# A change to a kernel

A Trainium2 kernel in raw Bass. Each change is traced through the code before it is run; then its result is given, and at the end why.

## The inputs

From the reference program:

~~~python
D_MODEL = 1024
BATCH = 1
SEQ = 512
DEPTH = 1
HEAD_DIM = 64
A_HEADS = D_MODEL // 128
B_HEADS = D_MODEL // 256
C_HEADS = D_MODEL // 256
A_DIM = A_HEADS * HEAD_DIM
B_DIM = B_HEADS * HEAD_DIM
C_DIM = C_HEADS * HEAD_DIM
D_MIX = A_DIM + B_DIM + C_DIM
IN_SPLITS = (A_DIM, A_DIM, A_DIM, A_HEADS, 2 * B_DIM, B_DIM, B_HEADS, B_HEADS, B_DIM, C_DIM, C_DIM, C_DIM, C_DIM)
IN_WIDTH = 3 * A_DIM + A_HEADS + 4 * B_DIM + 2 * B_HEADS + 4 * C_DIM
Q_BLOCK = 128
MLSTM_CHUNK = 64
HGRN_CHUNK = 16
MLSTM_CONV = 4
FFN_CONV = 3
D_FF = ((8 * D_MODEL // 3 + 255) // 256) * 256
EPS = 1e-6
ROPE_THETA = 10000.0
NORM_EPS = 1e-6
DIFF_HEADS = 4
DIFF_HEAD_DIM = 64
DIFF_V_DIM = 2 * DIFF_HEAD_DIM
DIFF_WIDTH = DIFF_HEADS * DIFF_V_DIM
DIFF_QK_COLS = DIFF_HEADS * 2 * DIFF_HEAD_DIM
MLA_HEADS = 4
MLA_NOPE = 128
MLA_ROPE = 64
MLA_V = 128
MLA_Q_RANK = 384
MLA_KV_RANK = 256
MLA_WIDTH = MLA_HEADS * MLA_V
IN_COLS = sum(SPLIT_SIZES)
_drawn_inputs = setup_inputs
def setup_inputs(seed=0):
    out = dict(first_inputs(seed))
    for name, value in second_inputs(seed + 1).items():
        if name != "x":
            out[name + "_2"] = value
    return out
def setup_inputs(seed=0):
    import zlib
    import numpy as np
    out = dict(_drawn_inputs(seed))
    spreads = {}
    factors = {'a_q_g': 5.184,
     'a_k_g': 5.099,
     'out_g': 4.174,
     'norm_ffn_g': 4.647,
     'ffn_conv_b': 4.396,
     'norm_in_2': 3.403,
     'diff_lambda_q1_2': 43.584,
     'diff_lambda_q2_2': 8.0,
     'diff_lambda_k2_2': 8.0,
     'diff_subln_2': 22.538,
     'mla_q_norm_2': 8.0,
     'mla_kv_norm_2': 8.0,
     'diff_lambda_k1_2': 8.0}
    for name, (base, spread) in spreads.items():
        noise = np.random.default_rng([zlib.crc32(name.encode()), seed]).standard_normal(out[name].shape)
        drawn = base * np.exp(spread * noise) if base else spread * noise
        out[name] = __import__('jax').numpy.asarray(drawn.astype(out[name].dtype))
    for name, factor in factors.items():
        out[name] = (out[name] * factor).astype(out[name].dtype)
    return out
~~~

## The kernel

This version passes the check below. Parts that the changes do not touch are left out, as marked.

~~~python
from contextlib import ExitStack
import numpy as np
import concourse.bass as bass
from concourse import mybir
F32 = mybir.dt.float32
F32R = mybir.dt.float32r
BF16 = mybir.dt.bfloat16
I32 = mybir.dt.int32
ACT = mybir.ActivationFunctionType
ALU = mybir.AluOpType
AX = mybir.AxisListType
P = 128
T = 512
NB = T // P
D = 1024
KD = D // P
HD = 64
AH, BH, CH = 8, 4, 4
# ... lines 19 to 22 left out
FHALF = (12, FT - 12)
# ... lines 24 to 30 left out
OFF_AQ, OFF_AK, OFF_AV, OFF_AF, OFF_BQK, OFF_BV, OFF_BI, OFF_BF, OFF_BO, OFF_CQ, OFF_CF, OFF_CI, OFF_CG, _ = (
# ... lines 32 to 35 left out
for _name, _n in [("g_ffn", 8), ("g_in2", 8), ("g_out", 8), ("b_aq", 4), ("b_ak", 4), ("b_bqk", 4),
                  ("b_bo", 2), ("b_cq", 2), ("b_cf", 2), ("b_cg", 2), ("g_cq2", 3), ("g_ckv", 2), ("lb", 2),
                  ("w_bconv", 16), ("g_sub", 1), ("g_aq", 1), ("g_ak", 1), ("b_gate", 1), ("w_fconv", 132),
                  ("b_fconv", 44)]:
# ... lines 40 to 42 left out
for _name, _n in [("ident", 128), ("ones", 128), ("blk", 128), ("neg", 128), ("tri", 128), ("chunk", 128),
                  ("rep", 128), ("win", 96), ("inchunk", 8), ("sel", 8), ("eps", 1), ("freq", 1), ("sign", 1), ("halfpi", 1)]:
# ... lines 45 to 50 left out
        at, n = CCOL[name]
# ... lines 52 to 69 left out
def two_blocks(nc, x_d, w_in_d, b_in_d, w_gate_d, w_out_d, w_up_d, w_down_d, pos_d, w_in2_d, lam_d, w_uq_d, w_ukv_d,
               w_pd_d, w_pm_d, w_out2_d, g_mix_d, g_fin_d, par_d, con_d, out_d):
    ctx = ExitStack()
    with ctx:
        base = 1152
        def sb(name, shape, dt, kib):
            return nc.alloc_sbuf_tensor_at(name, shape, dt, offset=base + int(round(kib * KIB)))
        def sem(name):
            return ctx.enter_context(nc.semaphore(name))
# ... lines 79 to 81 left out
        act_step, dve_step = (sem(n) for n in ("act_step", "dve_step"))
# ... lines 83 to 87 left out
        hg_a, hg_a_used, hg_q, hg_att_s, hg_kdT_mm, hg_kdT_s = (
            sem(n) for n in ("hg_a", "hg_a_used", "hg_q", "hg_att_s", "hg_kdT_mm", "hg_kdT_s"))
        hg_vx, hg_u_mm, hg_u_s, hg_scan, hg_rep_mm, hg_dm, hg_o_mm, hg_n, hg_done = (
            sem(n) for n in ("hg_vx", "hg_u_mm", "hg_u_s", "hg_scan", "hg_rep_mm", "hg_dm", "hg_o_mm", "hg_n", "hg_done"))
        nrm_sq, nrm_mm, nrm_rs, nrm_done, qk_done = (sem(n) for n in ("nrm_sq", "nrm_mm", "nrm_rs", "nrm_done", "qk_done"))
# ... lines 93 to 97 left out
        ya_var, ya_rs, ya_n, ya_hi, ys_hi, y_lo = (sem(n) for n in ("ya_var", "ya_rs", "ya_n", "ya_hi", "ys_hi", "y_lo"))
        n_sq, n_mm, n_rs, col_mm, n_hi, n_lo = (sem(n) for n in ("n_sq", "n_mm", "n_rs", "col_mm", "n_hi", "n_lo"))
        gate_on, gd_z, gm_z, gd_on, gm_on = (sem(n) for n in ("gate_on", "gd_z", "gm_z", "gd_on", "gm_on"))
        zp_zero, conv_g, conv_u, silu_ready, hidden, hid_hi, hid_lo = (
            sem(n) for n in ("zp_zero", "conv_g", "conv_u", "silu_ready", "hidden", "hid_hi", "hid_lo"))
        rot_ready, sin_ready, cos_ready, lam_s, lam_e, lam_done, rope_z, rope_done = (
            sem(n) for n in ("rot_ready", "sin_ready", "cos_ready", "lam_s", "lam_e", "lam_done", "rope_z", "rope_done"))
        dif_s_mm, dif_m, dif_e, dif_c, dif_t_mm, dif_pt, dif_v_mm, dif_o_free = (
# ... lines 106 to 113 stand in the diff
            sem(n) for n in ("ssf_ready", "xo_g", "f_var", "f_rs", "out_act", "out_dve", "out_done"))
        raw_in = [sem(f"raw_in{i}") for i in range(2)]
        tile_done = sem("tile_done")
        ring_free = [sem(f"ring_free{i}") for i in range(2)]
# ... lines 118 to 128 left out
        M = 104
# ... lines 130 to 188 left out
        sdg = sb("sdg", [P, 4, T], F32, M + 50)
# ... lines 190 to 193 left out
        kr = sb("kr", [P, T], F32, M + 96)
# ... lines 195 to 199 left out
        on2 = sb("on2", [P, 4, P], F32, M + 22)
        sq2 = sb("sq2", [P, 4, P], F32, M + 24)
# ... lines 202 to 210 stand in the diff
        latL = [sb(f"latL{i}", [P, T], F32R, M + (82, 84, 86, 88, 116)[i]) for i in range(5)]
        mH = sb("mH", [P, KD, T], F32R, M + 26)
        mL = sb("mL", [P, KD, T], F32R, M + 42)
# ... lines 214 to 222 left out
        bank = [ctx.enter_context(nc.psum_tensor(f"bank{i}", [P, T], F32)) for i in range(6)]
# ... lines 224 to 230 left out
        def sm(n):
            at = sm_at[0]
            sm_at[0] += n
            assert sm_at[0] <= 300
            return small[:, at:at + n]
# ... lines 236 to 239 left out
        gq8 = sm(1)
        colB = sm(32)
        denB, recB = sm(4), sm(4)
        msB, rsB = sm(16), sm(16)
# ... lines 244 to 250 stand in the diff
        nlam = sm(1)
        gsub = sm(1)
        ssf = sm(16)
        sst, rsf = sm(4), sm(4)
# ... lines 255 to 257 left out
        def chunk(name, *areas):
            parts, at = [], 0
            for sources in areas:
                if not isinstance(sources, list):
                    sources = [sources]
                nk, n = sources[0].shape[1], sum(src.shape[2] for src in sources)
# ... lines 264 to 271 left out
        def tile(name, of=None):
            tile_at[name] = len(tiles)
            tiles.append(name)
            if of is not None:
                last_use[chunk_of[of]] = len(tiles) - 1
# ... lines 277 to 287 left out
        def stage(*s):
            order.append(s)
# ... lines 290 to 307 left out
        for kind, at in (("a_q", OFF_AQ), ("a_k", OFF_AK), ("a_v", OFF_AV)):
# ... lines 309 to 311 left out
        def in_tile(kind, i, of):
            tile((kind, i), of)
            stage(kind, i)
# ... lines 315 to 333 left out
        in_tile("c_g", 0, "c_g")
        attend(2)
        stage("gate_math")
        in_tile("c_g", 1, "c_g")
# ... lines 338 to 413 stand in the diff
            tile(("wo_a", j), f"wo_a{j // 4}")
# ... lines 415 to 430 left out
        def down_half(half):
            k0, nk = half * FHALF[0], FHALF[half]
# ... lines 433 to 450 left out
        for kind, at in (("dq", OFF_DQ), ("dk", OFF_DK), ("dv", OFF_DV)):
# ... lines 452 to 459 left out
        for c in range(2):
            in2_chunk(f"dg{c}", [(OFF_DG + 256 * c, 256)])
# ... lines 462 to 508 stand in the diff
            chunk(f"pj{c}", k_pd[:, :, 256 * c:256 * c + 256], k_pm[:, :, 256 * c:256 * c + 256])
            for kind, of in (("gd", f"gd{c}"), ("gm", f"gm{c}"), ("pd", f"pj{c}"), ("pm", f"pj{c}")):
                for i in (2 * c, 2 * c + 1):
                    tile((kind, i), of)
# ... lines 513 to 520 left out
        def upto(name):
            return tile_at[name] + 1
        def bank_free(name):
            return ring_free[tile_at[name] % 2]
        def drains(name):
            return tile_at[name] // 2 + 1
        def at_ring(name):
            return ring[tile_at[name] % 2]
        def v3(ap, b):
            return ap.rearrange("p (a b) -> p a b", b=b)
# ... lines 531 to 537 left out
        def _(sp):
# ... lines 539 to 545 left out
            for c, (name, parts, n) in enumerate(chunks):
# ... lines 547 to 557 left out
                if c == 0:
                    for i, (at, w) in enumerate(((OFF_AV, 512), (OFF_BV, 256), (OFF_CI, 256))):
                        to = (0, 512, 768)[i]
# ... lines 561 to 583 left out
        def _(pe):
# ... lines 585 to 589 left out
            def product(out, pairs, last=True, before=None):
                for n, ((ah, al), (bh, bl)) in enumerate(pairs):
                    if before is not None:
                        before(n)
                    pe.matmul(out, ah, bh, start=(n == 0), stop=False)
                    pe.matmul(out, ah, bl, start=False, stop=False)
                    mm = pe.matmul(out, al, bh, start=False, stop=(last and n == len(pairs) - 1))
                return mm
# ... lines 598 to 602 left out
            def channels(name, of, col, acts, nk=KD, part=0, before=None, turn=0):
                out = open_bank(name)
                wh, wl = weights(of, part)
# ... lines 606 to 609 left out
            def tokens(name, of, i, acts):
                out = open_bank(name)
                wh, wl = weights(of)
# ... lines 613 to 619 left out
            for s in order:
# ... lines 621 to 647 left out
                elif kind == "hg_att":
# ... lines 649 to 651 left out
                    first = 0 if n == 0 else j
# ... lines 653 to 663 left out
                elif kind == "hg_rep":
                    p, hh = s[1:]
# ... lines 666 to 671 left out
                    pe.matmul(bank[2 + hh][:], cc("rep", slice(32 * hh, 32 * hh + LC)), attS[32 * hh:32 * hh + LC, p, :],
                              start=True, stop=True).then_inc(hg_rep_mm, 1)
                elif kind == "hg_u":
# ... lines 675 to 680 stand in the diff
                    for hh in range(2):
                        mm = pe.matmul(bank[4 + n % 2][64 * hh:64 * hh + 64, :], kdT[:, p, b, 64 * hh:64 * hh + 64],
                                       Vx[2 * (n % 2) + hh][:], start=True, stop=True)
# ... lines 684 to 789 left out
                elif kind == "wo_b":
# ... lines 791 to 795 left out
                    wh, wl = weights(f"wo_b{j // 4}")
                    col = P * (j % 4)
                    product(out[:], [((wh[:, k, col:col + P], wl[:, k, col:col + P]), (hH[:, 4 + k, :], hL[:, 4 + k, :])) for k in range(4)],
                            last=False)
# ... lines 800 to 820 left out
                elif kind in ("gate", "up"):
                    def first(k):
                        pe.wait_ge(n_lo, k + 1)
                    channels(s, f"{kind}{s[1] // 2}", P * (s[1] % 2), act, before=first if s == ("gate", 0) else None, turn=KD // 2)
# ... lines 825 to 835 stand in the diff
                    channels(s, f"{kind}{s[1] // 2}", P * (s[1] % 2), act, before=first if s == ("dq", 0) else None)
# ... lines 837 to 843 left out
                elif kind == "lat_norm":
# ... lines 845 to 848 left out
                        mm = pe.matmul(out[:], cc("ones"), latS[n][:], start=(n == which[0]), stop=(n == which[-1]))
# ... lines 850 to 857 stand in the diff
                        st = [(wh[:, k, :], wl[:, k, :]) for k in range(3)]
                    elif kind == "qr":
                        wh, wl = weights("uqr")
                        st = [(wh[:, k, P * i:P * i + P], wl[:, k, P * i:P * i + P]) for k in range(3)]
                    else:
                        wh, wl = weights("ukv")
                        st = [(wh[:, k, 256 * i:256 * i + P], wl[:, k, 256 * i:256 * i + P]) for k in range(2)]
                    first = 3 if kind == "kn" else 0
                    product(out[:], [(w, (latH[first + k][:], latL[first + k][:])) for k, w in enumerate(st)]).then_inc(tile_done, 1)
                elif kind == "mv":
                    b = s[1]
                    out = open_bank(s)
                    wh, wl = weights("ukv")
                    of = [w.rearrange("p k (h n) -> p k h n", h=4) for w in (wh, wl)]
# ... lines 872 to 896 left out
                elif kind in ("dif_v", "mla_v"):
# ... lines 898 to 901 left out
                    pt, o_free, v_mm = (dif_pt, dif_o_free, dif_v_mm) if name == "dif" else (mla_pt, mla_o_free, mla_v_mm)
                    pe.wait_ge(pt, u + 1)
                    if h == 0:
                        if qb >= 2:
                            pe.wait_ge(o_free, qb - 1)
                    if u == 0 and name == "dif":
                        pe.wait_ge(bank_free(("dv", 3)), drains(("dv", 3)))
# ... lines 909 to 911 left out
                    mm.then_inc(v_mm, 1)
# ... lines 913 to 919 stand in the diff
                elif kind == "mla_s":
                    u = s[1]
                    qb, h = mla[u]
                    n = (qb + 1) * P
                    r = slice(64 * (h % 2), 64 * (h % 2) + 64)
                    if u == 0:
                        for b in range(2, 4):
                            pe.wait_ge(bank_free(("mv", b)), drains(("mv", b)))
# ... lines 928 to 934 left out
                elif kind == "mla_t":
# ... lines 936 to 942 left out
                    mm.then_inc(mla_t_mm, 1)
                elif kind in ("pd", "pm"):
# ... lines 945 to 948 left out
                    channels(s, f"pj{i // 2}", P * (i % 2), (oH[:, at:at + 4, :], oL[:, at:at + 4, :]), nk=4, part=0 if kind == "pd" else 1)
                elif kind == "out":
# ... lines 951 to 963 stand in the diff
        @block.scalar
        def _(act):
            steps = [0]
# ... lines 967 to 973 stand in the diff
                    b = s[1]
# ... lines 975 to 978 left out
                    A(var_x[:, b:b + 1], ss_x[:, b:b + 1], ACT.Ln, bias=cc("eps"), scale=1.0 / D).then_inc(act_step, 1)
                    act.wait_ge(act_step, step())
                    A(rs_x[:, b:b + 1], var_x[:, b:b + 1], ACT.Exp, scale=-0.5).then_inc(x_rs, 1)
# ... lines 982 to 1002 left out
                elif kind == "b_o":
                    act.wait_ge(tile_done, upto(s))
                    A(bo[:, s[1], :], at_ring(s)[:], ACT.Sigmoid, bias=pc("b_bo", s[1])).then_inc(bank_free(s), 1)
                elif kind == "gates":
                    act.wait_ge(tile_done, upto(s))
                    A(gz[:], at_ring(s)[0:96, :], ACT.Identity, bias=pc("b_gate", r=slice(0, 96))).then_inc(bank_free(s), 1)
                elif kind == "gate_math":
                    act.wait_ge(bank_free(("gates", 0)), drains(("gates", 0)))
                    A(g1[:], gz[:], ACT.Abs).then_inc(act_step, 1)
                    act.wait_ge(act_step, step())
# ... lines 1013 to 1018 stand in the diff
                    i = s[1]
                    dst, b = {"b_qk": (bqk[:, i, 3:T + 3], "b_bqk"), "a_q": (qT[:, i, :], "b_aq"), "a_k": (kT[:, i, :], "b_ak")}[kind]
                    act.wait_ge(tile_done, upto(s))
# ... lines 1022 to 1031 left out
                elif kind == "hg_u":
                    p, b = s[1:]
                    n = HG["u", p, b]
                    act.wait_ge(hg_u_mm, n + 1)
# ... lines 1036 to 1053 stand in the diff
                    A(scr[n % 2][:], scr[n % 2][:], ACT.Exp, scale=-0.5).then_inc(nrm_rs, 1)
                elif kind == "conv":
                    t = s[1]
                    act.wait_ge(conv_b, t + 1)
                    A(qkB[:, t, :], qkB[:, t, :], ACT.Silu).then_inc(qkB_ready, 1)
# ... lines 1059 to 1062 left out
                elif kind == "yb_norm":
# ... lines 1064 to 1066 left out
                    A(rsB, msB, ACT.Exp, scale=-0.5).then_inc(yb_rs, 1)
                elif kind == "fox_s":
# ... lines 1069 to 1071 left out
                    act.wait_ge(fox_m, u + 1)
                    if u >= 2:
# ... lines 1074 to 1085 stand in the diff
                    i = s[1]
                    src = (bo if i < 2 else cg)[:, i % 2, :]
                    if i == 0:
                        act.wait_ge(bank_free(("yb", 0)), drains(("yb", 0)))
                        act.wait_ge(bank_free(("yb", 1)), drains(("yb", 1)))
                        act.wait_ge(hg_done, 2)
                        act.wait_ge(tile_done, upto(("a_v", 3)))
                    A(hH[:, 4 + i, :], src, ACT.Identity).then_inc(ys_hi, 1)
# ... lines 1094 to 1097 left out
                elif kind == "n_sq":
                    i, j = s[1:]
                    src = ("wo_a", j) if i == 0 else ("down", 1, j)
# ... lines 1101 to 1126 left out
                elif kind == "rope_tables":
# ... lines 1128 to 1132 left out
                    A(lame, lams, ACT.Exp).then_inc(lam_e, 1)
                elif kind in ("dq", "dk", "qr", "kr"):
                    n = {"dq": 0, "dk": 4, "kr": 8, "qr": 9}[kind] + s[1]
                    act.wait_ge(tile_done, upto(s))
                    if n >= 2:
                        act.wait_ge(rope_done, n - 1)
                    z, o = zs[n % 2], at_ring(s)
                    for g in range(4):
# ... lines 1141 to 1150 stand in the diff
                    qb, h = dif[u]
                    n = (qb + 1) * P
# ... lines 1153 to 1155 left out
                    for m in range(2):
                        act.wait_ge(dif_m, 2 * u + m + 1)
                        if m == 0:
                            if u >= 2:
                                act.wait_ge(dif_t_mm, u - 1)
                            if u >= 2:
# ... lines 1162 to 1173 stand in the diff
                    qb = s[1]
                    act.wait_ge(bank_free(s), drains(s))
                    if qb == 0:
                        act.wait_ge(tile_done, upto(("mv", 3)))
                    A(oH[:, 4:8, qb * P:qb * P + P], yt2[:], ACT.Identity).then_inc(o_hi, 1)
                elif kind == "lat":
                    i = s[1]
                    act.wait_ge(bank_free(s), drains(s))
                    A(latS[i][:], lat[i][:], ACT.Square).then_inc(lat_sq, 1)
                elif kind == "lat_norm":
                    i = s[1]
                    act.wait_ge(tile_done, upto(s))
                    if i == 0:
                        act.wait_ge(rope_done, 9)
                    else:
                        act.wait_ge(lat_t, 3)
# ... lines 1190 to 1195 stand in the diff
                elif kind in ("qn", "kn"):
                    act.wait_ge(tile_done, upto(s))
                    A((qn if kind == "qn" else kn)[:, s[1], :], at_ring(s)[:], ACT.Identity, scale=MLA_SCALE if kind == "qn" else 1.0).then_inc(bank_free(s), 1)
                elif kind == "mv":
                    act.wait_ge(tile_done, upto(s))
                    A(mv[:, s[1], :], at_ring(s)[:], ACT.Identity).then_inc(bank_free(s), 1)
# ... lines 1202 to 1210 left out
                elif kind in ("gd", "gm"):
                    i = s[1]
                    act.wait_ge(bank_free(s), drains(s))
                    gate = (sgd if kind == "gd" else sgm)[i % 2][:]
# ... lines 1215 to 1244 left out
        def _(dve):
            steps = [0]
            def step():
                steps[0] += 1
                return steps[0]
            TT, TS, STT, CP = dve.tensor_tensor, dve.tensor_scalar, dve.scalar_tensor_tensor, dve.tensor_copy
            def wide(ap, n):
                return ap.unsqueeze(2).broadcast_to([ap.shape[0], ap.shape[1], n])
            def low(hi, full, dst):
                return TT(dst, full, hi.bitcast(F32), ALU.subtract)
            for s in order:
# ... lines 1256 to 1381 left out
                elif kind == "hg_rep":
                    p, hh = s[1:]
                    n = 2 * p + hh
                    dve.wait_ge(hg_rep_mm, n + 1)
# ... lines 1386 to 1392 stand in the diff
                        dve.wait_ge(hg_u_mm, n - 1)
                    if n == 0:
                        dve.wait_ge(hg_a_used, LC)
                    for hh in range(2):
                        c = (2 * p + hh) * HD
                        ins = TT(Vx[2 * (n % 2) + hh][:], ci[:, b, c:c + HD].unsqueeze(1).broadcast_to([P, 8, HD]),
                                 wide(cc("inchunk"), HD), ALU.mult)
                    ins.then_inc(hg_vx, 1)
# ... lines 1401 to 1497 left out
                elif kind == "fox_t":
                    u = s[1]
                    qb, h = fox[u]
                    n = (qb + 1) * P
                    dve.wait_ge(fox_t_mm, u + 1)
# ... lines 1503 to 1509 stand in the diff
                    dve.wait_ge(dve_step, step())
                    if qb >= 1:
                        dve.wait_ge(tile_done, upto(("ya", qb - 1)))
                    TT(on[:], v3(bank[4 + qb % 2][:], HD), wide(recA, HD), ALU.mult).then_inc(fox_o_free, 1)
# ... lines 1514 to 1517 left out
                    dve.wait_ge(dve_step, step())
# ... lines 1519 to 1525 stand in the diff
                    low(hH[:, 0:4, t], yt[:], hL[:, 0:4, t]).then_inc(y_lo, 1)
                    dve.wait_ge(y_lo, 4 + qb + 1)
                elif kind == "y_split":
# ... lines 1529 to 1536 left out
                elif kind == "n_split":
                    i, j = s[1:]
                    src = ("wo_a", j) if i == 0 else ("down", 1, j)
# ... lines 1540 to 1585 left out
                elif kind == "rope_tables":
# ... lines 1587 to 1592 left out
                    parts = [6.28125, float(np.float32(two_pi - 6.28125)), 0.0]
                    parts[2] = float(two_pi - parts[0] - parts[1])
                    magic = 1.5 * 2.0 ** 23
                    for which in range(2):
# ... lines 1597 to 1608 left out
                        src = angT
                        for part in parts:
                            STT(dst[:], turn[:], -part, src[:], ALU.mult, ALU.add).then_inc(dve_step, 1)
                            dve.wait_ge(dve_step, step())
                            src = dst
# ... lines 1614 to 1673 left out
                elif kind == "dif_s":
                    u = s[1]
                    qb, h = dif[u]
                    n = (qb + 1) * P
                    for m in range(2):
# ... lines 1679 to 1685 stand in the diff
                    dve.wait_ge(dif_e, 2 * u + 2)
                    r0, r1 = (rsum2[:, 8 * (qb % 2) + 4 * m + h:8 * (qb % 2) + 4 * m + h + 1] for m in range(2))
                    w, rc = wgt2[:, u % 2:u % 2 + 1], rec2[:, u % 2:u % 2 + 1]
                    dve.reciprocal(rc, r1).then_inc(dve_step, 1)
                    dve.wait_ge(dve_step, step())
                    TS(w, r0, rc, nlam, ALU.mult, ALU.mult).then_inc(dve_step, 1)
# ... lines 1692 to 1697 stand in the diff
                    CP(PT2[u % 2][:, 0:n], bank[2 + u % 2][:, 0:n]).then_inc(dif_pt, 1)
                elif kind == "mla_s":
# ... lines 1700 to 1702 left out
                    dve.wait_ge(mla_s_mm, u + 1)
                    dve.tensor_reduce(nmx[:, u % 4:u % 4 + 1], bank[u % 2][:, 0:n], AX.X, ALU.max, negate=True).then_inc(mla_m, 1)
                elif kind == "mla_t":
                    u = s[1]
                    qb, h = mla[u]
                    n = (qb + 1) * P
                    dve.wait_ge(mla_t_mm, u + 1)
# ... lines 1710 to 1729 stand in the diff
                        dve.wait_ge(dve_step, step())
# ... lines 1731 to 1743 stand in the diff
                        TT(yt2[:], v3(at_ring(s)[:], P), gate[:, :, t], ALU.mult).then_inc(bank_free(s), 1)
                    n = qb + (0 if kind == "yd" else NB)
# ... lines 1746 to 1752 stand in the diff
                        g = pc("g_cq2", n) if i == 0 else pc("g_ckv", n - 3)
                        STT(lat[n][:], lat[n][:], g, rsl[:], ALU.mult, ALU.mult).then_inc(lat_t, 1)
                    for n in ((0, 1, 2), (3, 4))[i]:
                        dve.wait_ge(lat_hi, n + 1)
                        low(latH[n][:], lat[n][:], latL[n][:]).then_inc(lat_lo, 1)
                elif kind in ("pd", "pm"):
# ... lines 1759 to 1762 left out
                    src = (sgd if kind == "pd" else sgm)[i % 2]
# ... lines 1764 to 1808 left out
        at, n = PCOL[name]
# ... lines 1810 to 1813 left out
    for name, at, n in (("b_aq", OFF_AQ, 512), ("b_ak", OFF_AK, 512), ("b_bqk", OFF_BQK, 512), ("b_bo", OFF_BO, 256),
                        ("b_cq", OFF_CQ, 256), ("b_cf", OFF_CF, 256), ("b_cg", OFF_CG, 256)):
# ... lines 1816 to 1826 left out
    for row, at, n in ((0, OFF_AF, AH), (32, OFF_BI, BH), (64, OFF_BF, BH)):
# ... lines 1828 to 1845 left out
~~~

## The check

Each version is built for the chip and then run in the instruction-level simulator with its race detector on. The run must end, and the outputs must be finite and agree with the reference within bounds. A version can fail by a data race, a semaphore race, a deadlock, NaN or inf, wrong values, a read of memory that it has not written, or a refusal by the build. The simulator fills memory that was never written with NaN and refuses most reads of bytes that still belong to an earlier tile.

## Change 1, to the kernel above

~~~diff
--- before.py
+++ after.py
@@ -106,8 +106,8 @@
             sem(n) for n in ("dif_s_mm", "dif_m", "dif_e", "dif_c", "dif_t_mm", "dif_pt", "dif_v_mm", "dif_o_free"))
         yd_var, yd_rs, yd_n = (sem(n) for n in ("yd_var", "yd_rs", "yd_n"))
         lat_sq, lat_mm, lat_rs, lat_t, lat_hi, lat_lo = (sem(n) for n in ("lat_sq", "lat_mm", "lat_rs", "lat_t", "lat_hi", "lat_lo"))
-        mla_s_mm, mla_m, mla_e, mla_t_mm, mla_pt, mla_v_mm, mla_o_free, ym_n = (
-            sem(n) for n in ("mla_s_mm", "mla_m", "mla_e", "mla_t_mm", "mla_pt", "mla_v_mm", "mla_o_free", "ym_n"))
+        mla_s_mm, mla_m, mla_e, mla_t_mm, mla_pt, mla_v_mm, mla_o_free = (
+            sem(n) for n in ("mla_s_mm", "mla_m", "mla_e", "mla_t_mm", "mla_pt", "mla_v_mm", "mla_o_free"))
         o_hi, o_lo = (sem(n) for n in ("o_hi", "o_lo"))
         gated_d, gated_m, merged, m_hi, m_lo = (sem(n) for n in ("gated_d", "gated_m", "merged", "m_hi", "m_lo"))
         ssf_ready, xo_g, f_var, f_rs, out_act, out_dve, out_done = (
@@ -202,9 +202,9 @@
         qn = sb("qn", [P, 4, T], F32, M + 26)
         kn = sb("kn", [P, 4, T], F32, M + 34)
         mv = sb("mv", [P, NB, T], F32, M + 42)
-        qr = sb("qr", [P, 2, T], F32, M + 50)
-        Pm = [sb(f"Pm{i}", [P, T], F32, M + 54 + 2 * i) for i in range(2)]
-        smg = sb("smg", [P, 4, T], F32, M + 108)
+        qr = sb("qr", [P, 2, T], F32, M + 108)
+        Pm = [sb(f"Pm{i}", [P, T], F32, M + 112 + 2 * i) for i in range(2)]
+        smg = sb("smg", [P, 4, T], F32, M + 50)
         latH = [sb(f"latH{i}", [P, T], F32R, M + (66, 68, 70, 72, 102)[i]) for i in range(5)]
         latS = [sb(f"latS{i}", [P, T], F32, M + (66, 68, 70, 72, 102)[i]) for i in range(5)]
         lat = [sb(f"lat{i}", [P, T], F32, M + (82, 84, 86, 88, 116)[i]) for i in range(5)]
@@ -244,7 +244,7 @@
         nmx = sm(4)
         rsum = sm(16)
         recA, msA, rsA = sm(8), sm(8), sm(8)
-        rsum2, rec2, wgt2 = sm(16), sm(4), sm(2)
+        rsum2, rec2, rec4, wgt2 = sm(16), sm(2), sm(4), sm(2)
         ms2, rs2 = sm(4), sm(4)
         lams = sm(2)
         lame = sm(2)
@@ -338,76 +338,92 @@
         stage("hg_att_out")
         stage("hg_kdT", 0)
         stage("hg_kdT", 1)
+        stage("conv", 0)
         in_tile("c_i", 0, "c_i")
+        stage("gate_exp")
+        def each(kind, p, parts):
+            for i in parts:
+                stage(kind, p, i)
+        each("hg_vx", 0, (0, 1))
+        in_tile("c_i", 1, "c_i")
+        each("hg_u", 0, (0, 1))
+        each("hg_vx", 0, (2, 3))
         stage("gate_cols")
-        stage("conv", 0)
-        in_tile("c_i", 1, "c_i")
-        def values(p, blocks):
-            for b in blocks:
-                stage("hg_u", p, b)
-        def spread(p):
-            for hh in range(2):
-                stage("hg_rep", p, hh)
-        values(0, (0, 1))
-        spread(0)
+        each("hg_rep", 0, (0, 1))
         in_tile("b_v", 0, "b_v")
-        values(0, (2, 3))
+        each("hg_u", 0, (2, 3))
         stage("hg_scan", 0)
+        stage("conv", 1)
         in_tile("b_v", 1, "b_v")
-        stage("conv", 1)
+        each("hg_vx", 1, (0, 1))
+        in_tile("a_q", 0, "a_q0")
         stage("hg_o", 0)
-        in_tile("a_q", 0, "a_q0")
+        stage("hg_sq", 0)
+        stage("conv", 2)
+        in_tile("a_q", 1, "a_q0")
         stage("hg_y", 0)
-        values(1, (0, 1))
-        in_tile("a_q", 1, "a_q0")
-        values(1, (2, 3))
-        spread(1)
+        each("hg_u", 1, (0, 1))
+        each("hg_vx", 1, (2, 3))
+        in_tile("a_q", 2, "a_q1")
+        each("hg_u", 1, (2, 3))
+        each("hg_rep", 1, (0, 1))
         stage("hg_scan", 1)
-        in_tile("a_q", 2, "a_q1")
-        stage("conv", 2)
+        stage("conv", 3)
+        in_tile("a_q", 3, "a_q1")
+        in_tile("a_k", 0, "a_k0")
         stage("hg_o", 1)
-        in_tile("a_q", 3, "a_q1")
+        stage("hg_sq", 1)
+        in_tile("a_k", 1, "a_k0")
         stage("hg_y", 1)
-        stage("conv", 3)
-        for i in range(8):
-            kind, t = ("a_k", "a_v")[i // 4], i % 4
-            in_tile(kind, t, f"{kind}{t // 2}")
-            if i % 2 == 0:
-                stage("ml", i // 2)
-            else:
-                stage("ml_o", i // 2)
+        stage("qk_sq", 0)
+        stage("ml", 0)
+        rest = [("a_k", 2, "a_k1"), ("a_k", 3, "a_k1")] + [("a_v", i, f"a_v{i // 2}") for i in range(4)] + [("b_o", i, "b_o") for i in range(2)]
+        for i, (kind, t, of) in enumerate(rest):
+            in_tile(kind, t, of)
             stage("qk_norm", i)
-        stage("yb_norm")
+            if i + 1 < 8:
+                stage("qk_sq", i + 1)
+            if i < BH:
+                stage("ml_o", i)
+            if i + 1 < BH:
+                stage("ml", i + 1)
+            if i == BH:
+                stage("yb_norm")
         for half in range(2):
             chunk(f"wo_b{half}", k_out[:, 4:8, 512 * half:512 * half + 512])
         for half in range(2):
             chunk(f"wo_a{half}", k_out[:, 0:4, 512 * half:512 * half + 512])
-        fill = [[("b_o", 0)], [("b_o", 1)], [("yb", 0), ("yb", 1)], [("y_split", i) for i in range(4)]]
-        fill += [[("wo_b", j)] for j in range(KD)]
-        fill_at = dict(zip((1, 4, 7, 8, 10, 13, 16, 19, 22, 25, 28), fill))
-        fill_of = {"b_o": lambda j: "b_o", "yb": lambda j: None, "wo_b": lambda j: f"wo_b{j // 4}"}
-        def fillers(group):
-            for f in group:
-                if f[0] in fill_of:
-                    tile(f, fill_of[f[0]](f[1]))
-                stage(*f)
         fox = [(qb, h) for qb in range(NB) for h in range(AH)]
-        for u in range(len(fox)):
-            if u == 0:
-                stage("fox_s", 0)
-            if u + 1 < len(fox):
-                stage("fox_s", u + 1)
-            fillers(fill_at.get(u, []))
-            stage("fox_t", u)
-            if u >= 1:
-                stage("fox_v", u - 1)
-            if u % AH == 2 and u > AH:
-                tile(("ya", u // AH - 1))
-                stage("ya", u // AH - 1)
-        stage("fox_v", len(fox) - 1)
-        fillers(fill[-1])
-        tile(("ya", NB - 1))
-        stage("ya", NB - 1)
+        def attention(name, heads, norm, fill_at):
+            n = NB * heads
+            for u in range(n + 7):
+                if u < n:
+                    stage(name + "_s", u)
+                if name == "dif" and 1 <= u < n + 1:
+                    stage(name + "_c", u - 1)
+                if 2 <= u < n + 2:
+                    stage(name + "_t", u - 2)
+                if 3 <= u < n + 3:
+                    stage(name + "_v", u - 3)
+                    if (u - 3) % heads == heads - 1:
+                        stage(norm + "_n", (u - 3) // heads)
+                if u >= 5 and (u - 5) % heads == heads - 1 and (u - 5) // heads < NB:
+                    tile((norm, (u - 5) // heads))
+                    stage(norm, (u - 5) // heads)
+                for f in fill_at.get(u, []):
+                    if f[0] in no_tile:
+                        stage(*f)
+                    elif len(f) == 3:
+                        in_tile(*f)
+                    else:
+                        tile(f)
+                        stage(*f)
+        no_tile = ("y_split", "gate_act", "lat_t")
+        def wo_b(*js):
+            return [("wo_b", j, f"wo_b{j // 4}") for j in js]
+        attention("fox", AH, "ya", {
+            1: [("yb", 0), ("yb", 1)], 2: [("y_split", i) for i in range(4)], 6: wo_b(0), 10: wo_b(1), 14: wo_b(2), 19: wo_b(3),
+            24: wo_b(4), 34: wo_b(5, 6), 37: wo_b(7)})
         def sums(i, j):
             stage("n_sum", i, j)
         for j in range(KD):
@@ -462,47 +478,20 @@
         in2_chunk("cq0", [(OFF_CQ2, 256)])
         in2_chunk("cq1", [(OFF_CQ2 + 256, P)], [(OFF_KR, 64)] * 2)
         in2_chunk("ckv", [(OFF_CKV, 256)])
-        dif = [(qb, h) for qb in range(NB) for h in range(4)]
-        def attention(name, units, tag, fill_at):
-            for u in range(len(units)):
-                if u == 0:
-                    stage(name + "_s", 0)
-                if u + 1 < len(units):
-                    stage(name + "_s", u + 1)
-                for f in fill_at.get(u, []):
-                    if f[0] == "lat_norm":
-                        tile(f)
-                        stage(*f)
-                    else:
-                        in_tile(*f)
-                stage(name + "_t", u)
-                if u >= 1:
-                    stage(name + "_v", u - 1)
-                if u % 4 == 2 and u > 4:
-                    tile((tag, u // 4 - 1))
-                    stage(tag, u // 4 - 1)
-            stage(name + "_v", len(units) - 1)
-            tile((tag, NB - 1))
-            stage(tag, NB - 1)
-        lats = [("lat", i, ("cq0", "cq0", "cq1", "ckv", "ckv")[i]) for i in range(5)]
-        attention("dif", dif, "yd", {
-            0: [("dg", 0, "dg0")], 1: [("dg", 1, "dg0")], 3: [("dg", 2, "dg1")], 4: [("dg", 3, "dg1")], 6: lats[0:1], 8: lats[1:2],
-            9: lats[2:3], 11: [("kr", 0, "cq1")], 12: [("lat_norm", 0)], 13: lats[3:4], 14: lats[4:5], 15: [("lat_norm", 1)]})
         chunk("uqn", *[k_uq[:, :, h, 0:128] for h in range(4)])
         chunk("uqr", [k_uq[:, :, h, 128:192] for h in range(4)])
         chunk("ukv", k_ukv)
-        for i in range(4):
-            in_tile("qn", i, "uqn")
-        for i in range(2):
-            in_tile("qr", i, "uqr")
-        for i in range(4):
-            in_tile("kn", i, "ukv")
-        for i in range(4):
-            in_tile("mv", i, "ukv")
         for c in range(2):
             in2_chunk(f"mg{c}", [(OFF_MG + 256 * c, 256)])
-        mla = [(qb, h) for qb in range(NB) for h in range(4)]
-        attention("mla", mla, "ym", {u: [("mg", i, f"mg{i // 2}")] for i, u in enumerate((0, 1, 3, 4))})
+        dif = mla = [(qb, h) for qb in range(NB) for h in range(4)]
+        lats = [("lat", i, ("cq0", "cq0", "cq1", "ckv", "ckv")[i]) for i in range(5)]
+        attention("dif", 4, "yd", {
+            0: [("dg", 0, "dg0")], 1: [("dg", 1, "dg0")], 2: [("dg", 2, "dg1")], 3: [("dg", 3, "dg1")], 4: [("gate_act", "dg")],
+            5: lats[0:1], 7: lats[1:2], 8: lats[2:3], 10: [("kr", 0, "cq1")], 11: lats[3:4], 12: [("lat_norm", 0)], 13: lats[4:5],
+            14: [("lat_t", 0)], 15: [("lat_norm", 1)], 17: [("lat_t", 1)],
+            18: [("qn", i, "uqn") for i in range(4)] + [("qr", 0, "uqr"), ("qr", 1, "uqr")] + [("kn", i, "ukv") for i in range(4)],
+            20: [("mv", i, "ukv") for i in range(4)]})
+        attention("mla", 4, "ym", {0: [("mg", 0, "mg0")], 1: [("mg", 1, "mg0")], 2: [("mg", 2, "mg1")], 3: [("mg", 3, "mg1")], 4: [("gate_act", "mg")]})
         for c in range(4):
             chunk(f"gd{c}", k_in2[:, :, OFF_GD + 256 * c:OFF_GD + 256 * c + 256])
             chunk(f"gm{c}", k_in2[:, :, OFF_GM + 256 * c:OFF_GM + 256 * c + 256])
@@ -675,6 +664,8 @@
                     p, b = s[1:]
                     n = HG["u", p, b]
                     pe.wait_ge(hg_kdT_s, 2)
+                    if n == NB:
+                        pe.wait_ge(nrm_rs, 1)
                     pe.wait_ge(hg_vx, n + 1)
                     if n >= 2:
                         pe.wait_ge(hg_u_s, n - 1)
@@ -825,11 +816,12 @@
                 elif kind == "down":
                     half, j = s[1:]
                     k0, nk = half * FHALF[0], FHALF[half]
-                    pe.wait_ge(hid_lo, k0 + nk)
+                    def first(k):
+                        pe.wait_ge(hid_lo, k0 + k + 1)
                     out = open_bank(s)
                     wh, wl = weights(f"down{half}{j}")
                     product(out[:], [((wh[:, k, :], wl[:, k, :]), (hidH[:, (k0 + k) % HSLOT, :], hidL[:, (k0 + k) % HSLOT, :]))
-                                     for k in range(nk)]).then_inc(tile_done, 1)
+                                     for k in range(nk)], before=first if j == 0 else None).then_inc(tile_done, 1)
                 elif kind in ("dq", "dk", "dg", "mg", "gd", "gm"):
                     def first(k):
                         pe.wait_ge(n_lo, KD + k + 1)
@@ -850,8 +842,8 @@
                     mm.then_inc(tile_done, 1)
                 elif kind in ("qn", "qr", "kn"):
                     i = s[1]
-                    if kind == "qn" and i == 0:
-                        pe.wait_ge(lat_lo, 5)
+                    if i == 0:
+                        pe.wait_ge(lat_lo, 5 if kind == "kn" else 3)
                     out = open_bank(s)
                     if kind == "qn":
                         wh, wl = weights("uqn", i)
@@ -913,7 +905,7 @@
                 elif kind in ("yd", "ym"):
                     qb = s[1]
                     out = open_bank(s)
-                    pe.wait_ge((yd_n if kind == "yd" else ym_n), qb + 1)
+                    pe.wait_ge(yd_n if kind == "yd" else mla_o_free, qb + 1)
                     for h in range(4):
                         mm = pe.transpose(out[:, h * P:h * P + P], on2[:, h, :], ident)
                     mm.then_inc(tile_done, 1)
@@ -951,13 +943,14 @@
                     c, i = s[1:]
                     out = open_bank(s)
                     wh, wl = weights(f"w_out2{c}")
-                    if c == 0 and i == 0:
-                        pe.wait_ge(m_lo, KD)
+                    def first(k):
+                        pe.wait_ge(m_lo, k + 1)
                     for e in range(2):
                         b = 2 * i + e
                         t = slice(b * P, b * P + P)
                         to = out[:, 256 * e:256 * e + 256]
-                        product(to, [((mH[:, k, t], mL[:, k, t]), (wh[:, k, :], wl[:, k, :])) for k in range(KD)], last=False)
+                        product(to, [((mH[:, k, t], mL[:, k, t]), (wh[:, k, :], wl[:, k, :])) for k in range(KD)], last=False,
+                                before=first if (c, i, e) == (0, 0, 0) else None)
                         for j in range(2):
                             mm = pe.matmul(out[:, 256 * e + P * j:256 * e + P * j + P], xT[:, 2 * c + j, t], ident, start=False, stop=(j == 1))
                     mm.then_inc(tile_done, 1)
@@ -967,7 +960,14 @@
             def step():
                 steps[0] += 1
                 return steps[0]
-            A = act.activation
+            loaded = [None]
+            def A(out, src, func, **more):
+                home = {ACT.Exp: "natural_log_exp_and_others", ACT.Ln: "natural_log_exp_and_others", ACT.Silu: "silu_and_others",
+                        ACT.Sin: "silu_and_others", ACT.Sigmoid: "sigmoid_and_others"}.get(func)
+                if home is not None and home != loaded[0]:
+                    loaded[0] = home
+                    act.preload_act_table_set(home)
+                return act.activation(out, src, func, **more)
             for s in order:
                 kind = s[0]
                 if kind == "x_norm":
@@ -1013,6 +1013,7 @@
                     A(g1[:], g1[:], ACT.Exp, scale=-1.0).then_inc(act_step, 1)
                     act.wait_ge(act_step, step())
                     A(g1[:], g1[:], ACT.Ln, bias=1.0).then_inc(gate_ln, 1)
+                elif kind == "gate_exp":
                     act.wait_ge(gate_m, 1)
                     A(g3[32:36, :], g3[32:36, :], ACT.Exp, scale=-1.0).then_inc(gate_rows, 1)
                 elif kind in ("b_qk", "a_q", "a_k"):
@@ -1036,18 +1037,21 @@
                     if p == 1:
                         act.wait_ge(hg_o_mm, 1)
                     A(U[:, :, 8 * b:8 * b + 8], bank[4 + n % 2][:].rearrange("p (c e) -> p e c", e=HD), ACT.Identity).then_inc(hg_u_s, 1)
-                elif kind in ("hg_y", "qk_norm"):
-                    i = s[1]
-                    n = i + (2 if kind == "qk_norm" else 0)
+                elif kind in ("hg_sq", "qk_sq"):
+                    i = s[1]
+                    n = i + (2 if kind == "qk_sq" else 0)
                     if n >= 2:
                         act.wait_ge(nrm_done, n - 1)
-                    if kind == "hg_y":
+                    if kind == "hg_sq":
                         act.wait_ge(hg_o_mm, i + 1)
                         src = bank[i][:]
                     else:
                         src = (qT if i < 4 else kT)[:, i % 4, :]
-                        act.wait_ge(bank_free(("a_q" if i < 4 else "a_k", i % 4)), drains(("a_q" if i < 4 else "a_k", i % 4)))
+                        of = ("a_q" if i < 4 else "a_k", i % 4)
+                        act.wait_ge(bank_free(of), drains(of))
                     A(scr[n % 2][:], src, ACT.Square).then_inc(nrm_sq, 1)
+                elif kind in ("hg_y", "qk_norm"):
+                    n = s[1] + (2 if kind == "qk_norm" else 0)
                     act.wait_ge(nrm_mm, n + 1)
                     A(scr[n % 2][:], bank[4][:], ACT.Ln, bias=cc("eps"), scale=1.0 / HD).then_inc(act_step, 1)
                     act.wait_ge(act_step, step())
@@ -1074,12 +1078,14 @@
                         act.wait_ge(fox_t_mm, u - 1)
                     A(Pf[u % 2][:, 0:n], bank[u % 2][:, 0:n], ACT.Exp, bias=nmx[:, u % 4:u % 4 + 1],
                       accum_out=rsum[:, 8 * (qb % 2) + h:8 * (qb % 2) + h + 1]).then_inc(fox_e, 1)
-                elif kind == "ya":
+                elif kind == "ya_n":
                     qb = s[1]
                     act.wait_ge(ya_var, qb + 1)
                     A(msA, msA, ACT.Ln).then_inc(act_step, 1)
                     act.wait_ge(act_step, step())
                     A(rsA, msA, ACT.Exp, scale=-0.5).then_inc(ya_rs, 1)
+                elif kind == "ya":
+                    qb = s[1]
                     act.wait_ge(bank_free(s), drains(s))
                     A(hH[:, 0:4, qb * P:qb * P + P], yt[:], ACT.Identity).then_inc(ya_hi, 1)
                 elif kind == "y_split":
@@ -1141,10 +1147,10 @@
                         f = g ^ 1
                         ins = A(z[32 * g:32 * g + 32, :], o[32 * f:32 * f + 32, :], ACT.Identity)
                     ins.then_inc(rope_z, 1)
-                elif kind in ("dg", "mg"):
-                    i = s[1]
-                    act.wait_ge(bank_free(s), drains(s))
-                    gate = (sdg if kind == "dg" else smg)[:, i, :]
+                elif kind == "gate_act":
+                    for i in range(4):
+                        act.wait_ge(bank_free((s[1], i)), drains((s[1], i)))
+                    gate = (sdg if s[1] == "dg" else smg)[:]
                     A(gate, gate, ACT.Silu).then_inc(gate_on, 1)
                 elif kind == "dif_s":
                     u = s[1]
@@ -1162,12 +1168,14 @@
                                 act.wait_ge(dif_c, u - 1)
                         A(P2[2 * (u % 2) + m][:, 0:n], bank[m][:, 0:n], ACT.Exp, bias=nmx[:, 2 * (u % 2) + m:2 * (u % 2) + m + 1],
                           accum_out=rsum2[:, 8 * (qb % 2) + 4 * m + h:8 * (qb % 2) + 4 * m + h + 1]).then_inc(dif_e, 1)
-                elif kind == "yd":
+                elif kind == "yd_n":
                     qb = s[1]
                     act.wait_ge(yd_var, qb + 1)
                     A(ms2, ms2, ACT.Ln).then_inc(act_step, 1)
                     act.wait_ge(act_step, step())
                     A(rs2, ms2, ACT.Exp, scale=-0.5).then_inc(yd_rs, 1)
+                elif kind == "yd":
+                    qb = s[1]
                     act.wait_ge(bank_free(s), drains(s))
                     A(oH[:, 0:4, qb * P:qb * P + P], yt2[:], ACT.Identity).then_inc(o_hi, 1)
                 elif kind == "ym":
@@ -1190,6 +1198,8 @@
                     A(rsl[:], at_ring(s)[:], ACT.Ln, bias=cc("eps"), scale=1.0 / (384, 256)[i]).then_inc(bank_free(s), 1)
                     act.wait_ge(bank_free(s), drains(s))
                     A(rsl[:], rsl[:], ACT.Exp, scale=-0.5).then_inc(lat_rs, 1)
+                elif kind == "lat_t":
+                    i = s[1]
                     for n in ((0, 1, 2), (3, 4))[i]:
                         act.wait_ge(lat_t, n + 1)
                         A(latH[n][:], lat[n][:], ACT.Identity).then_inc(lat_hi, 1)
@@ -1386,7 +1396,7 @@
                     if p >= 1:
                         dve.wait_ge(hg_o_mm, p)
                     TT(Dm[hh][:], v3(bank[2 + hh][:], P), cc("chunk").unsqueeze(1).broadcast_to([P, NB, P]), ALU.mult).then_inc(hg_dm, 1)
-                elif kind == "hg_u":
+                elif kind == "hg_vx":
                     p, b = s[1:]
                     n = HG["u", p, b]
                     if n >= 2:
@@ -1503,7 +1513,7 @@
                     if u >= 2:
                         dve.wait_ge(fox_v_mm, u - 1)
                     CP(PTs[u % 2][:, 0:n], bank[2 + u % 2][:, 0:n]).then_inc(fox_pt, 1)
-                elif kind == "ya":
+                elif kind == "ya_n":
                     qb = s[1]
                     dve.wait_ge(fox_v_mm, AH * (qb + 1))
                     dve.reciprocal(recA, rsum[:, 8 * (qb % 2):8 * (qb % 2) + 8]).then_inc(dve_step, 1)
@@ -1519,7 +1529,11 @@
                     TS(msA, msA, 1.0 / HD, EPS, ALU.mult, ALU.add).then_inc(ya_var, 1)
                     dve.wait_ge(ya_rs, qb + 1)
                     TT(on[:], on[:], wide(rsA, HD), ALU.mult).then_inc(ya_n, 1)
+                elif kind == "ya":
+                    qb = s[1]
                     dve.wait_ge(tile_done, upto(s))
+                    if qb >= 1:
+                        dve.wait_ge(ya_hi, qb)
                     TT(yt[:], v3(at_ring(s)[:], P), wide(pc("g_out", 0, 4), P), ALU.mult).then_inc(bank_free(s), 1)
                     dve.wait_ge(ya_hi, qb + 1)
                     t = slice(qb * P, qb * P + P)
@@ -1679,7 +1693,7 @@
                         dve.wait_ge(dif_s_mm, 2 * u + m + 1)
                         dve.tensor_reduce(nmx[:, 2 * (u % 2) + m:2 * (u % 2) + m + 1], bank[m][:, 0:n], AX.X, ALU.max,
                                           negate=True).then_inc(dif_m, 1)
-                elif kind == "dif_t":
+                elif kind == "dif_c":
                     u = s[1]
                     qb, h = dif[u]
                     n = (qb + 1) * P
@@ -1692,6 +1706,10 @@
                     dve.wait_ge(dve_step, step())
                     a, b = P2[2 * (u % 2)], P2[2 * (u % 2) + 1]
                     STT(a[:, 0:n], b[:, 0:n], w, a[:, 0:n], ALU.mult, ALU.add).then_inc(dif_c, 1)
+                elif kind == "dif_t":
+                    u = s[1]
+                    qb, h = dif[u]
+                    n = (qb + 1) * P
                     dve.wait_ge(dif_t_mm, u + 1)
                     if u >= 2:
                         dve.wait_ge(dif_v_mm, u - 1)
@@ -1710,20 +1728,19 @@
                     if u >= 2:
                         dve.wait_ge(mla_v_mm, u - 1)
                     CP(PT2[u % 2][:, 0:n], bank[2 + u % 2][:, 0:n]).then_inc(mla_pt, 1)
-                elif kind in ("yd", "ym"):
+                elif kind in ("yd_n", "ym_n"):
                     qb = s[1]
-                    o_free, v_mm = (dif_o_free, dif_v_mm) if kind == "yd" else (mla_o_free, mla_v_mm)
+                    own = kind == "yd_n"
+                    o_free, v_mm = (dif_o_free, dif_v_mm) if own else (mla_o_free, mla_v_mm)
                     dve.wait_ge(v_mm, 4 * (qb + 1))
-                    at = (8 if kind == "yd" else 4) * (qb % 2)
-                    dve.reciprocal(rec2, rsum2[:, at:at + 4]).then_inc(dve_step, 1)
-                    dve.wait_ge(dve_step, step())
-                    if qb >= 1:
-                        dve.wait_ge(tile_done, upto((kind, qb - 1)))
-                    elif kind == "ym":
-                        dve.wait_ge(tile_done, upto(("yd", NB - 1)))
-                    TT(on2[:], v3(bank[4 + qb % 2][:], P), wide(rec2, P), ALU.mult).then_inc(o_free, 1)
+                    at = (8 if own else 4) * (qb % 2)
+                    dve.reciprocal(rec4, rsum2[:, at:at + 4]).then_inc(dve_step, 1)
+                    dve.wait_ge(dve_step, step())
+                    if qb >= 1 or not own:
+                        dve.wait_ge(tile_done, upto(("yd" if own else "ym", qb - 1) if qb >= 1 else ("yd", NB - 1)))
+                    TT(on2[:], v3(bank[4 + qb % 2][:], P), wide(rec4, P), ALU.mult).then_inc(o_free, 1)
                     dve.wait_ge(o_free, qb + 1)
-                    if kind == "yd":
+                    if own:
                         TT(sq2[:], on2[:], on2[:], ALU.mult).then_inc(dve_step, 1)
                         dve.wait_ge(dve_step, step())
                         dve.tensor_reduce(ms2, sq2[:], AX.X, ALU.add).then_inc(dve_step, 1)
@@ -1731,13 +1748,13 @@
                         TS(ms2, ms2, 1.0 / P, EPS, ALU.mult, ALU.add).then_inc(yd_var, 1)
                         dve.wait_ge(yd_rs, qb + 1)
                         TT(on2[:], on2[:], wide(rs2, P), ALU.mult).then_inc(yd_n, 1)
-                    else:
-                        dve.engine_nop().then_inc(ym_n, 1)
+                elif kind in ("yd", "ym"):
+                    qb = s[1]
                     dve.wait_ge(tile_done, upto(s))
                     t = slice(qb * P, qb * P + P)
                     gate = sdg if kind == "yd" else smg
                     first = 0 if kind == "yd" else 4
-                    dve.wait_ge(gate_on, 4 if kind == "yd" else 8)
+                    dve.wait_ge(gate_on, 1 if kind == "yd" else 2)
                     if kind == "yd":
                         STT(yt2[:], v3(at_ring(s)[:], P), gsub, gate[:, :, t], ALU.mult, ALU.mult).then_inc(bank_free(s), 1)
                     else:
@@ -1746,7 +1763,7 @@
                     dve.wait_ge(o_hi, n + 1)
                     low(oH[:, first:first + 4, t], yt2[:], oL[:, first:first + 4, t]).then_inc(o_lo, 1)
                     dve.wait_ge(o_lo, n + 1)
-                elif kind == "lat_norm":
+                elif kind == "lat_t":
                     i = s[1]
                     dve.wait_ge(lat_rs, i + 1)
                     for n in ((0, 1, 2), (3, 4))[i]:
~~~

### Trace

1. Hunks in order.
   - `ym_n` semaphore dropped.
   - `qr` to M+108, `Pm` to M+112, `smg` to M+50.
   - `rec2` split into `rec2` (2) and `rec4` (4).
   - Stage order rebuilt: `hg_vx`, `hg_sq`, `qk_sq`, `gate_exp` split off; b_o moved before fox; one `attention` for fox, dif and mla with score lead 2; `*_n`, `dif_c`, `lat_t`, `gate_act` split off; qn, qr, kn and mv moved into the dif tail.
   - PE: `nrm_rs` wait at `n == NB`; per-k waits in `down` and `out`; `lat_lo` 3 or 5; ym waits on `mla_o_free`.
   - ACT: table preloads in `A`, and the split branches.
   - DVE: the split branches, a `ya_hi` wait, `gate_on` 1 and 2.

2. Space. `qr` is 2·512·4 = 4 KiB at 108..112, `Pm` is 2·2 KiB at 112..116, `smg` is 8 KiB at 50..58. The set only trades places. lat[4] begins at 116, so nothing overlaps it. `small` grows by two columns against 300; its total is left out.

3. `smg` now lies exactly on `sdg` (M+50). Could an mg drain hit a gate still being read? The last reader of `sdg` is the STT of yd(3), at dif u=20. DVE then passes `dve.wait_ge(o_hi, n + 1)`, and ACT reaches `o_hi` only after that STT's `bank_free`. The mg tiles begin in mla at u=0. `gate_act` takes `bank_free` of each mg tile as its drain before touching `smg`, and yd's gate activation finished before `gate_on` 1. Ordered.

4. `qr` is written at dif u=18, before yd(3) at u=20. Old `qr` at M+50 would have struck `sdg`; the new place avoids that. What else lives at 108..116? Buffers used in mla (PT2, yt2, on2) could not overlap old `smg`. Score and value operands read by PE are finished, because dif_v(15) precedes qn and qr on PE and the matmuls complete in program order. Rope tables and `zs` are left out, so their addresses cannot be checked.

5. qn (26..34), kn (34..42) and mv (42..50) against `on2` (22..24) and `sq2` (24..26): disjoint. ACT writes them after `tile_done`, behind dif_v(15), so old q/k/v bytes have been read.

6. Lead-two loop, dif, u=5. PE runs s5, t3, v2. ACT exp 5 waits `dif_t_mm` ≥ 4, supplied by t3. PE t3 needs `dif_c` ≥ 4, made by c3 at u=4. s5 needs banks 0 and 1 after exp 4, and exp 4 needs t2, issued at u=4. No cycle. P2 slot 2·(5%2) was last read by t3 and c3, both awaited. First trips skip those waits by `u >= 2`. Last: u=18 gives v15, u=20 gives yd(3), and `n + 7` = 23 covers it. Fox and mla follow the same pattern: exp u waits t(u-2).

7. Normalizers. `bank[4 + qb % 2]` is rewritten for qb≥2 after `o_free` ≥ qb-1; yd_n(0) falls at u=6 and v for qb=2 begins at u=11. mla's first v follows PE yd(3), which waited `yd_n` 4, so banks 4 and 5 are free. `on2` is reused after `tile_done` of the prior yd or ym, and `("yd", 3)` for ym_n(0). PE ym on `mla_o_free` qb+1 is exactly the increment of the TT writing `on2`, so the removed nop is not missed. `rsum2` halves: the mla exps from u=8 on rewrite columns 0..3; the one at u=8 waits `mla_m` 9, produced on DVE after ym_n(0) at u=6.

8. `rec2[:, u % 2]` fits two columns; yd_n uses `rec4`, so dif_c no longer shares it.

9. Latents. lat_norm(0) at u=12 follows kr at u=10, so `rope_done` 9 arrives. lat_norm(1) at u=15 waits `lat_t` 3, issued by lat_t(0) at u=14. ACT lat_t(1) awaits `lat_t` 5 before qr writes `zs`, so any sharing with `rsl` is safe. qn and qr use latents 0..2 (`lat_lo` 3), kn uses 3 and 4 (5). Counts agree.

10. Norm ring. Does PE overwrite bank 4 while ACT reads it? Each sq is staged after the previous norm (`qk_norm i`, then `qk_sq i + 1`), so `nrm_sq` n+1 follows Ln n-1 on ACT's FIFO. hg_u n=4 also targets bank 4; its DVE operand now comes before hg_y(0), and the new `pe.wait_ge(nrm_rs, 1)` restores the order. `scr` keeps its `nrm_done` n-1.

11. hg_vx. n=4 and 5 wait `hg_u_mm` 3 and 4, from blocks (0,2) and (0,3) already staged. n=6 and 7 wait 5 and 6, from hg_u(1,0) and (1,1), staged before. n=4 on PE needs hg_y(0), also earlier. No deadlock.

12. `ci` is read sooner: n=0 comes right after c_i 0, and n=2 after c_i 1. c_i is 256 wide, two blocks to a tile, so the needed block exists. If DVE drains it, is the read ordered? The Trainium skill says the DRAIN does not make a VectorE read-after-write safe. Formerly conv steps and `hg_vx` could cover the drain; now `hg_u_mm` ≥ 1 rests on a vx issued before c_i 1. A wait closing the c_i branch would settle it, and that branch is left out. This remains the riskiest open place.

13. gate_cols now stands between hg_u and hg_rep. Its PSUM bank and waits are left out. `gate_exp` precedes it and supplies `gate_rows`, and DVE's `gate_m` comes from gate_math earlier.

14. b_o before fox: y_split writes `hH[:, 4 + i]` after `tile_done` of a_v 3, while b_o reads the activations later than a_v. ACT's own b_o branch waits `tile_done` upto b_o and precedes y_split on that queue, so it is covered. `ya` writes likewise.

15. `down` and `out` wait per k before the product's first matmul of that k; later tiles follow in PE order. `first` is passed only at j == 0 in each half, with k0 added. Fillers: `("wo_b", j, of)` has length 3 and enters `in_tile`; lat_norm and yb have length 2 and take `tile`; lat_t, gate_act and y_split take neither. Chunk declarations keep use order.

16. Table preloads: Exp and Ln share a set, as the skill states; Identity, Square and Abs are filler. That Sin sits in the silu set is not stated there.

17. Forecast. Every printed hazard closes. The riskiest proven access is `smg` over `sdg`, closed by `dve.wait_ge(o_hi, n + 1)` in yd(3). What stays open, in rank order: a race on `ci`, gate_cols' bank, and rope tables under `qr`. No printed line shows a fault, so a pass is forecast, with a data race the likeliest failure.

Verdict before the run: it passes the check (chance of passing: 66 in 100).

### Result

The version failed with a data race.

~~~text
RaceCondition: Single-core race (core 0)
READ(ci_88) without proper synchronization with prior op WRITE(ci_88) which is DVE instruction #104, but this READ is only synchronized with DVE instructions through #102.
Prior Instruction I-8349 : DVE TensorTensor wait:S[tile_done]>=20 out=[dt.float32@ci_88_set:[[1024, 128], [1, 512]]] in=[dt.float32@ring1_set:[[512, 128], [1, 512]], dt.float32@bias_t_90_set+768:[[1024, 128], [0, 2], [1, 256]]] op=AluOpType.add  update:S[ring_free1]++1
Current Instruction I-8351 : DVE TensorTensor wait:S[hg_a_used]>=16 out=[dt.float32@Vx0_72_set:[[512, 128], [1, 512]]] in=[dt.float32@ci_88_set:[[1024, 128], [0, 8], [1, 64]], dt.float32@con_59_set+992:[[1012, 128], [1, 8], [0, 64]]] op=AluOpType.mult 
~~~

## Trying a fix

Step 12 found it: `DVE instruction #104`, I-8349, drains c_i 0 into `ci`; I-8351, `hg_vx` n=0, reads it, covered only through #102. Each `hg_vx` must await the drain of tile b // 2; one wait there covers c_i 0 and c_i 1.

~~~diff
--- before.py
+++ after.py
@@ -1399,4 +1399,5 @@
                 elif kind == "hg_vx":
                     p, b = s[1:]
+                    dve.wait_ge(bank_free(("c_i", b // 2)), drains(("c_i", b // 2)))
                     n = HG["u", p, b]
                     if n >= 2:
~~~

The drain itself increments `ring_free1`, so the wait covers both blocks of c_i 0; blocks 2 and 3 wait for c_i 1. Both tiles are staged before their readers, so no deadlock arises, and later ring increments follow the counted ones. The first fault may hide another: `gate_cols`, the norm bank and whatever shares 108 to 116 with `qr` and `Pm` rest on left-out lines. A pass is likelier than not. Chance of passing: 68 in 100.

The patched version passed the check.

The run confirms that the wait closes the reported race and that no other fault stops the check; the patched version was not run on a chip. The patch cures the fault and gives up no part of the change. "Each `hg_vx` must await the drain" is too strong: n = 0 and n = 2 need the wait, and DVE's order then makes it already met at the other blocks. No run tested n = 2 alone.

## Why change 1 failed

The rule that decides the case comes from the message and the Trainium skill's VectorE page: program order on VectorE does not make a read-after-write safe without a semaphore. The wait has to be one that cannot be met before the write completes.

Before the change, `stage("gate_cols")`, `stage("conv", 0)` and the `c_i` 1 tile stood between the `c_i` 0 drain and the first read. A wait among them likely protected the read, though no printed line shows it.

Whether a chip would return stale data here is open: the VectorE page measured stale reads on trn2 when a `tensor_copy` read the tail of a tile the previous op had just written, while this read takes the first 64 of the 512 columns written. This exact pair is not run on a chip.

The trace in hindsight. Step 12 reached the place, then left it open: "A wait closing the c_i branch would settle it, and that branch is left out." The printed `hg_vx` branch already gave the warning: at n = 0 its one active wait is on `hg_a_used`, and none names the ring's semaphore.

Step 12 also left n = 2 unresolved: `hg_u_mm` 1 comes from the PE matmul on block 0, whose `Vx` operand DVE issued before the `c_i` 1 drain, so it does not cover that drain. The patched version covers it too; whether it races on its own was not run.

Step 17 ranked `ci` first among open places, yet said "Every printed hazard closes" and forecast a pass, against step 12.

To carry over. When a reordering moves a VectorE read close behind the VectorE write of the same buffer, find a wait that the write's own increment meets, or an increment ordered after the write's completion, or an explicit drain between the two; queue order does not count, nor does a wait that can be met before the write completes.
